# A change to a kernel

A Trainium2 kernel in raw Bass. Each change is traced through the code before it is run; then its result is given, and at the end why.

## The inputs

From the reference program:

~~~python
D_MODEL = 1024
BATCH = 1
SEQ = 256
DEPTH = 1
CHUNK = 64
N_META = 16
Q_BLOCK = 128
N_PAD = Q_BLOCK - N_META
PREFIX = N_PAD + N_META
MIX_WIDTH = D_MODEL
RET_HEADS = 4
RET_DV = (MIX_WIDTH // 2) // RET_HEADS
RET_DK = RET_DV // 2
FOX_HEADS = 8
FOX_DH = (MIX_WIDTH // 2) // FOX_HEADS
D_FF = 2816
CONV_W = 3
ROPE_BASE = 10000.0
EPS = 1e-6
NEG = -1e30
RET_QK = RET_HEADS * RET_DK
RET_V = RET_HEADS * RET_DV
FOX_W = FOX_HEADS * FOX_DH
SPLIT_POINTS = (RET_QK, 2 * RET_QK, 2 * RET_QK + RET_V, 2 * RET_QK + 2 * RET_V,
                2 * RET_QK + 2 * RET_V + FOX_W, 2 * RET_QK + 2 * RET_V + 2 * FOX_W,
                2 * RET_QK + 2 * RET_V + 3 * FOX_W)
IN_WIDTH = 2 * RET_QK + 2 * RET_V + 3 * FOX_W + FOX_HEADS
DEPTH_2 = 2
SB_HEADS = 8
SB_HEAD_DIM = 64
SB_WIDTH = SB_HEADS * SB_HEAD_DIM
CONV_CH = D_MODEL // 2
CONV_K = 31
NORM_EPS = 1e-6
LN_EPS = 1e-5
IN_SIZES = [SB_WIDTH, SB_WIDTH, SB_WIDTH, CONV_CH, CONV_CH, D_MODEL, D_MODEL]
def setup_inputs(seed=0):
    out = dict(first_inputs(seed))
    for name, value in second_inputs(seed + 1).items():
        if name != "x":
            out[name + "_2"] = value
    return out
def setup_inputs(seed=0):
    import zlib
    import numpy as np
    out = dict(_drawn_inputs(seed))
    spreads = {}
    factors = {'ret_norm_g': 5.411,
     'ffn_norm_g': 3.419,
     'conv_b': 5.02,
     'conv_b_2': 3.576,
     'conv_ln_b_2': 6.626}
    for name, (base, spread) in spreads.items():
        noise = np.random.default_rng([zlib.crc32(name.encode()), seed]).standard_normal(out[name].shape)
        drawn = base * np.exp(spread * noise) if base else spread * noise
        out[name] = __import__('jax').numpy.asarray(drawn.astype(out[name].dtype))
    for name, factor in factors.items():
        out[name] = (out[name] * factor).astype(out[name].dtype)
    return out
~~~

## The kernel

This version passes the check below. Parts that the changes do not touch are left out, as marked.

~~~python
from contextlib import ExitStack
import numpy as np
import concourse.bass as bass
from concourse import mybir
F32 = mybir.dt.float32
F32R = mybir.dt.float32r
ALU = mybir.AluOpType
ACT = mybir.ActivationFunctionType
P = 128
D = 1024
DC = D // P
SEQ, META = 256, 16
T = META + SEQ
FF = 2816
FC = FF // P
LAYERS = 2
RET_H, RET_DK, RET_DV, CHUNK = 4, 64, 128, 64
FOX_H, FOX_DH = 8, 64
SB_H, SB_DH = 8, 64
CONV_W, CONV_K = 3, 31
CC = 4
T_A, T_B = META - CONV_W + 1, META
# ... lines 23 to 32 left out
SBW, SB_SEG = 432, 144
FOX_A, FOX_B, FOX_W = slice(0, P), slice(P, 3 * P), 3 * P
FOX_MASK = FOX_W + T
FOX_LO = slice(32, 32 + FOX_H)
# ... lines 37 to 61 left out
for name, n in [("later", T), ("mask", FOX_MASK), ("dist", RETW), ("cos", T), ("sin", T), ("prob", 2 * FOX_W),
                ("probT", 2 * FOX_W), ("decay", 2 * RETW), ("qz", CC * P), ("wffg", DC * FOX_H),
                ("fbias", 1), ("lf", 3 * P), ("mx", 6), ("nmx", 4), ("rsum", 4), ("rinv", 4)]:
# ... lines 65 to 79 left out
for name, n in [("gate", 2 * (T + 2)), ("act", 2 * T), ("up", T), ("prod", 2 * T)]:
# ... lines 81 to 121 left out
FV, FQ, FK, RQ, RK, RV, RG = 0, 4, 5, 12, 14, 16, 20
ROTQ, ROTK, RET_O, RET_DECAY, RET_SQ = 0, 2, 12, 4, 8
SPARE_SUM, SPARE_MASK, SPARE_KEEP = 8, 9, 16
VV, QQ, GSB, GCV = 0, 4, 8, 16
def build(nc, hT, meta2, w8, w11, fbias, prm_d, cst1_d, cst_d, gain_d, out_d):
    ctx = ExitStack()
    with ctx:
        def sb(name, shape, dt=F32):
            return ctx.enter_context(nc.sbuf_tensor(name, shape, dt))
        def sem(name):
            return ctx.enter_context(nc.semaphore(name))
        raw = sb("raw", [P, 4, S11])
# ... lines 134 to 141 stand in the diff
        proj = sb("proj", [P, 24, T])
        vT = sb("vT", [P, 3, 512])
        scr = sb("scr", [P, SC_N])
        prm = sb("prm", [P, PRM_N])
        cst = sb("cst", [P, 4 * P + SBW])
        identr, hider = sb("identr", [P, P], F32R), sb("hider", [P, SBW], F32R)
        later_r, minus_r = sb("later_r", [P, P], F32R), sb("minus_r", [P, P], F32R)
        selr, tailr = sb("selr", [P, FOX_H], F32R), sb("tailr", [P, P], F32R)
        wffr = sb("wffr", [P, 2, DC * FOX_H], F32R)
        m2 = sb("m2", [P, DC, META])
        eps = sb("eps", [P, 3])
        tok_sum, tok_pre, tok_rec = sb("tok_sum", [P, 5]), sb("tok_pre", [P, 3]), sb("tok_rec", [P, 2])
        acc = sb("acc", [P, T])
        sq = sb("sq", [P, 2, T])
        rinv = sb("rinv", [P, T])
        gmix = sb("gmix", [P, 2 * DC])
# ... lines 158 to 181 left out
        mx, nmx, rsum, rsinv = (s1(x).rearrange("p (b n) -> p b n", b=2) for x in ("mx", "nmx", "rsum", "rinv"))
# ... lines 183 to 188 left out
        gate = s2("gate").rearrange("p (b n) -> p b n", b=2)
        actv = s2("act").rearrange("p (b n) -> p b n", b=2)
        upv = s2("up")
        prod = s2("prod").rearrange("p (b n) -> p b n", b=2)
# ... lines 193 to 199 left out
        W = [ctx.enter_context(nc.psum_tensor(f"W{i}", [P, 512], F32)) for i in range(4)]
        XP = ctx.enter_context(nc.psum_tensor("XP", [P, 2, 512], F32))
        XQ = ctx.enter_context(nc.psum_tensor("XQ", [P, 2, 512], F32))
        X = [XP[:, 0, :], XP[:, 1, :], XQ[:, 0, :], XQ[:, 1, :]]
# ... lines 204 to 207 left out
        lo_ready = [sem(f"lo_ready{j}") for j in range(4)]
        mm_done = sem("mm_done")
        evac_done = sem("evac_done")
        xh_ready, xl_ready = sem("xh_ready"), sem("xl_ready")
# ... lines 212 to 215 left out
        prod_ready, half_added = sem("prod_ready"), sem("half_added")
# ... lines 217 to 249 left out
                             "hide_ready", "tap_first", "keep_high", "keep_low"))
        ln_step, ln_sum, ln_mm, ln_cent, ln_sq, ln_sqrt, ln_rcp, ln_norm, ln_silu, s_hi, s_lo = (
            sem(x) for x in ("ln_step", "ln_sum", "ln_mm", "ln_cent", "ln_sq", "ln_sqrt", "ln_rcp", "ln_norm",
                             "ln_silu", "s_hi", "s_lo"))
        sig_ready, mix_ready, mix_hi, mix_lo = (
            sem(x) for x in ("sig_ready", "mix_ready", "mix_hi", "mix_lo"))
        h_turned, h_moved = sem("h_turned"), sem("h_moved")
        tok_mm, tok_res, tok_sq, pre_ready, tok_gain, tok_root, tok_ready, out_vector, out_scalar, out_sent = (
            sem(x) for x in ("tok_mm", "tok_res", "tok_sq", "pre_ready", "tok_gain", "tok_root", "tok_ready", "out_vector",
                             "out_scalar", "out_sent"))
        block = ctx.enter_context(nc.Block())
        def split_base(p):
            return DC * p
# ... lines 263 to 269 stand in the diff
            return (XQ[:, 0, T_A:T], XQ[:, 1, T_A:T], XP[:, 0, T_A:T], proj[:, RG + 3, T_A:])[hd]
        def ret_last(hd):
            at = (0, 0, 3 * P, T)[hd]
            return X[hd][0:T - 2 * P, at:at + 64]
        POOL_ALL, SHARED, POOL_NONE = (0, 1, 2, 3), (0, 2), ()
        def ahead(j, own, nxt):
            return (0, 3, *own) if j == 0 else (1, j - 1, *nxt)
        K8A, K8S, K8D, K11 = (S8, POOL_ALL), (S8, SHARED), (S8, POOL_NONE), (S11, SHARED)
        @block.sync
        def _(sp):
            def load(g, src, j, cols, first=False):
                if not first:
                    sp.wait_ge(hi_ready[j], g)
                    sp.wait_ge(lo_ready[j], g)
# ... lines 284 to 356 left out
        def _(pool):
            def lo(g, j, cols):
                pool.wait_ge(hi_ready[j], g + 1)
                pool.tensor_tensor(wlo[:, j, 0:cols], raw[:, j, 0:cols], whi[:, j, 0:cols].bitcast(F32),
                                   ALU.subtract).then_inc(lo_ready[j], 1)
# ... lines 362 to 422 left out
        def _(act):
            def hi(g, j, cols, first=False):
                act.wait_ge(raw_landed[j], 16 * g + 16)
                if not first:
                    act.wait_ge(mm_done, 4 * g + j - 3)
                act.activation(whi[:, j, 0:cols], raw[:, j, 0:cols], ACT.Copy).then_inc(hi_ready[j], 1)
# ... lines 429 to 431 left out
            def sqrt_stat(p, t=0, fin=False):
                act.wait_ge(stat_mm, p + 1)
                act.activation(rinv[:, t:], X[3][:, t:T], ACT.Sqrt, scale=-1.0 / D if p > 1 else 1.0 / D,
# ... lines 435 to 440 left out
            def split_x(p, m, t=0):
                act.activation(xh[:, bass.ds(m, 1), t:], h[:, bass.ds(m, 1), t:], ACT.Copy,
# ... lines 443 to 445 left out
            def ffn_up(g, f, p, own, nxt, conv=False, t=0, fin=False):
                ta = T_A if conv else t
                def group(i, own, nxt, first=False):
                    for j in range(4):
# ... lines 450 to 452 left out
                        elif j == 2:
                            hi_ahead(g + i, 3, own, nxt)
                        if j % 2 == 0 and conv:
                            act.wait_ge(evac_done, 4 * (g + i) + j + 1)
                            act.activation(actv[:, b, t:], gate[:, b, t:T], ACT.Identity,
                                           scale=prm[:, bass.ds(PRM_CW1 + CONV_W * c, 1)],
                                           bias=prm[:, bass.ds(PRM_CB1 + c, 1)]).then_inc(cv_first, 1)
                        if j % 2 == 0:
                            if conv:
                                act.wait_ge(conv_ready, c + 1)
                            else:
                                act.wait_ge(evac_done, 4 * (g + i) + j + 1)
                            act.activation(actv[:, b, t:], gate[:, b, 2 + t:T + 2], ACT.Silu).then_inc(act_ready, 1)
                        else:
                            act.wait_ge(prod_ready, FC * f + c + 1)
                            act.activation(ah[:, bass.ds(c, 1), t:], gated(b, conv, t), ACT.Copy).then_inc(ah_ready, 1)
                if p > 1:
                    round_sum(p, ta, fin)
                hi_ahead(g, 0, own, own)
                sqrt_stat(p, ta, fin)
                hi_ahead(g, 1, own, own)
                hi_ahead(g, 2, own, own)
                if fin:
                    act.wait_ge(fin_mm, 1)
                    act.activation(fin_r[:, T_B:], X[2][:, T_B:T], ACT.Sqrt, scale=1.0 / D,
# ... lines 478 to 483 left out
            def residual_tail(p, m, b, n, t):
                act.wait_ge(acc_done, 8 * p + m - 1)
                act.wait_ge(evac_done, n)
                square(p, m, b, t)
                split_x(p, m, t)
            def two_norms_tail(p, m, b, n):
                act.wait_ge(acc_done, DC * p + m - 1)
                act.wait_ge(evac_done, n)
                act.activation(sq[:, b, T_B:], h[:, bass.ds(m, 1), T_B:], ACT.Square,
# ... lines 493 to 495 left out
                act.activation(actv[:, b, T_B:], h[:, bass.ds(m, 1), T_B:], ACT.Square).then_inc(fin_sq, 1)
                act.activation(xh[:, bass.ds(m, 1), T_B:], h[:, bass.ds(m, 1), T_B:], ACT.Copy,
                               scale=gmix[:, bass.ds(m, 1)]).then_inc(xh_ready, 1)
            def meta_split(p):
                act.wait_ge(mm_done, 4 * G_DN1)
                act.wait_ge(m2_landed, 16)
                for m in range(DC):
                    act.activation(xh[:, m, 0:META], m2[:, m, :], ACT.Copy,
                                   scale=prm[:, PRM_G + DC * p + m:PRM_G + DC * p + m + 1]).then_inc(meta_hi, 1)
            def ffn_down(g, p, nxt, t=0, two_norms=False):
                def group(i, nxt):
                    for j in range(4):
# ... lines 508 to 510 left out
                        elif j % 2:
# ... lines 512 to 549 left out
            def hi_quarters(k):
                cols = slice(k * S8 // 4, (k + 1) * S8 // 4)
                act.wait_ge(half_landed, 16)
                act.activation(whi[:, 0, cols], raw[:, 0, cols], ACT.Copy).then_inc(hi_first, 1)
            def hi_part(j, half):
                cols = slice(half * S8 // 2, (half + 1) * S8 // 2)
                act.wait_ge(raw_landed[j], 16)
                act.activation(whi[:, j, cols], raw[:, j, cols], ACT.Copy).then_inc(hi_ready[j] if half else hi_first, 1)
# ... lines 558 to 569 left out
            act.wait_ge(mm_done, 1)
# ... lines 571 to 576 left out
            def values_on_tokens(b, bank):
# ... lines 578 to 580 left out
                act.activation(vT[0:r, b, :], X[bank][0:r, :], ACT.Copy).then_inc(vt_ready, 1)
            def tail_query(c):
                act.wait_ge(evac_done, FQ + 2 * c + 1)
# ... lines 584 to 614 left out
            def ret_decay(hd):
                if hd == 0:
                    act.wait_ge(c1_landed, 16)
                elif hd == 2:
# ... lines 619 to 634 left out
            for s in range(4 * N_QKV1):
                if s - 3 in FOX_AT:
                    fox_probT(FOX_AT.index(s - 3))
                if s == TURN_V + 1:
                    for b, bank in enumerate((0, 1, 3)):
                        values_on_tokens(b, bank)
# ... lines 641 to 677 left out
            act.wait_ge(evac_done, 4 * N_QKV1)
# ... lines 679 to 688 left out
            ffn_up(G_UP1, 0, 1, K8D, K11, conv=True, t=T_B)
            ffn_down(G_DN1, 2, K8S, T_B, two_norms=True)
            def mixer(g, l, p, t):
# ... lines 692 to 722 left out
                for s in range(4 * N_MIX):
# ... lines 724 to 737 left out
                    if s < G_GLU and s % 2:
                        k = s // 2
                        act.wait_ge(evac_done, 4 * g + s + 1)
# ... lines 741 to 757 left out
                    if s == LN_FROM + 2:
                        act.wait_ge(evac_done, 4 * ga - DC)
# ... lines 760 to 776 left out
                act.wait_ge(evac_done, 4 * ga)
# ... lines 778 to 827 left out
            for l in range(LAYERS):
                layer(l, T_B if l == LAYERS - 1 else 0)
        @block.vector
        def _(dve):
            def lo_ahead(g, j, own, nxt):
                dg, slot, cols, pools = ahead(j, own, nxt)
                if slot not in pools:
                    dve.wait_ge(hi_ready[slot], g + dg + 1)
                    dve.tensor_tensor(wlo[:, slot, 0:cols], raw[:, slot, 0:cols], whi[:, slot, 0:cols].bitcast(F32),
                                      ALU.subtract).then_inc(lo_ready[slot], 1)
            def norm_factor(p, t=0):
                dve.wait_ge(sqrt_ready, p + 1)
                dve.reciprocal(rinv[:, t:], rinv[:, t:]).then_inc(r_ready, 1)
            def low_sum(p, t=0):
                dve.wait_ge(sum_hi, p - 1)
                dve.tensor_tensor(sum_r[:, 1, t:], acc[:, t:], sum_r[:, 0, t:].bitcast(F32), ALU.subtract).then_inc(sum_lo, 1)
# ... lines 844 to 849 stand in the diff
                                         prm[:, bass.ds(PRM_G + 8 * p + m, 1)],
                                         xh[:, bass.ds(m, 1), t:].bitcast(F32), ALU.mult, ALU.subtract).then_inc(xl_ready, 1)
            def add_square(p, m, b, t=0, first=False):
                dve.wait_ge(sq_ready, 8 * p + m + 1)
                dve.wait_ge(acc_zero, p + 1)
                if not first:
                    dve.wait_ge(acc_done, 8 * p + m)
                src = first_square(m) if isinstance(p, int) and p == 0 else sq[:, b, t:]
                dve.tensor_tensor(acc[:, t:], acc[:, t:], src, ALU.add).then_inc(acc_done, 1)
            def residual(p, m, bank, n, slabs, coef, t):
                dve.wait_ge(mm_done, n)
                dve.scalar_tensor_tensor(h[:, bass.ds(m, 1), t:], W[bank][:, t:T], coef, h[:, bass.ds(m, 1), t:],
                                         ALU.mult, ALU.add).then_inc(evac_done, slabs)
            def residual_halves(m, bank, n, coef, r):
                dve.wait_ge(mm_done, n)
                dve.scalar_tensor_tensor(h[:, bass.ds(m, 1), T_B:], W[bank][:, 0:T - T_B], coef, h[:, bass.ds(m, 1), T_B:],
                                         ALU.mult, ALU.add).then_inc(half_added, 1)
                dve.wait_ge(half_added, DC * r + m + 1)
                dve.scalar_tensor_tensor(h[:, bass.ds(m, 1), T_B:], W[bank][:, T - T_B:], coef, h[:, bass.ds(m, 1), T_B:],
                                         ALU.mult, ALU.add).then_inc(evac_done, 2)
            def residual_tail(p, m, b, n, t):
                dve.wait_ge(evac_done, n)
                add_square(p, m, b, t)
                take_lo(p, m, t)
            def clear_sum():
                dve.memset(acc[:, :], 0.0).then_inc(acc_zero, 1)
            def turn_tokens(m):
                dve.transpose(turned[:, m, :], h[:, m, T_B:]).then_inc(h_turned, 1)
# ... lines 878 to 890 stand in the diff
                                lo_ahead(g + i, j, own, nxt)
                            dve.wait_ge(evac_done, n)
                            w = [prm[:, bass.ds(PRM_CW1 + CONV_W * c + k, 1)] for k in range(CONV_W)]
                            dve.wait_ge(cv_first, c + 1)
                            dve.scalar_tensor_tensor(actv[:, b, tb:], gate[:, b, tb + 1:T + 1], w[1], actv[:, b, tb:],
                                                     ALU.mult, ALU.add).then_inc(cv_step, 1)
                            dve.wait_ge(cv_step, c + 1)
# ... lines 898 to 905 stand in the diff
                        if not (first and j in (0, early)) and not (conv and j % 2 == 0):
                            lo_ahead(g + i, j, own, nxt)
                        if j >= 2:
                            cc = 2 * i + j - 2
                            dve.wait_ge(ah_ready, FC * f + cc + 1)
                            dve.tensor_tensor(al[:, bass.ds(cc, 1), tb:], gated(j - 2, conv, tb),
                                              ah[:, bass.ds(cc, 1), tb:].bitcast(F32), ALU.subtract).then_inc(al_ready, 1)
                if p > 1:
                    low_sum(p, ta)
                lo_ahead(g, 0, own, own)
                norm_factor(p, ta)
                lo_ahead(g, early, own, own)
                group(0, own, own, first=True)
                if fin:
                    dve.wait_ge(fin_sqrt, 1)
                    dve.reciprocal(fin_r[:, T_B:], fin_r[:, T_B:]).then_inc(fin_ready, 1)
# ... lines 922 to 930 left out
            def two_norms_tail(p, m, b, n):
                dve.wait_ge(evac_done, n)
                add_square(p, m, b, T_B)
# ... lines 934 to 937 left out
                dve.tensor_tensor(fin_acc[:, T_B:], fin_acc[:, T_B:], actv[:, b, T_B:], ALU.add).then_inc(fin_add, 1)
                dve.wait_ge(xh_ready, split_base(p) + m + 1)
                dve.scalar_tensor_tensor(xl[:, m, T_B:], h[:, m, T_B:], gmix[:, m:m + 1], xh[:, m, T_B:].bitcast(F32),
                                         ALU.mult, ALU.subtract).then_inc(xl_ready, 1)
            def meta_tokens(p):
                dve.tensor_copy(h[:, :, 0:META], m2[:, :, :]).then_inc(meta_h, 1)
                dve.wait_ge(meta_sq, 1)
                a, n = prod[:, 0, 0:DC * META], DC * META
                for k in range(2):
                    n //= 2
                    dve.tensor_tensor(a[:, 0:n], a[:, 0:n], a[:, n:2 * n], ALU.add).then_inc(meta_sq, 1)
                    dve.wait_ge(meta_sq, k + 2)
                dve.scalar_tensor_tensor(acc[:, 0:META], a[:, 0:META], (EPS - EPS * EPS) * D / P, a[:, META:2 * META],
                                         ALU.add, ALU.add).then_inc(meta_sum, 1)
                for m in range(DC):
                    dve.wait_ge(meta_hi, m + 1)
                    dve.scalar_tensor_tensor(xl[:, m, 0:META], m2[:, m, :], prm[:, PRM_G + DC * p + m:PRM_G + DC * p + m + 1],
                                             xh[:, m, 0:META].bitcast(F32), ALU.mult, ALU.subtract).then_inc(meta_lo, 1)
            def gains():
# ... lines 957 to 960 left out
                dve.tensor_scalar(gmix[:, DC:], gmix[:, DC:], EPS, None, ALU.add).then_inc(gain_step, 1)
# ... lines 962 to 965 left out
                dve.tensor_tensor(prod[:, 0, 0:DC * META].rearrange("p (k n) -> p k n", k=DC), m2[:, :, :], m2[:, :, :],
                                  ALU.mult).then_inc(meta_sq, 1)
            def ffn_down(g, p, nxt, coef, t=0, two_norms=False, fin=False):
                def group(i, nxt):
                    for j in range(4):
                        lo_ahead(g + i, j, K11, nxt)
                        if j % 2 and fin:
                            m = 2 * i + j // 2
                            gain = PRM_G + DC * G_FIRST_LAST + m
                            dve.scalar_tensor_tensor(h[:, m, T_B:], h[:, m, T_B:], prm[:, gain:gain + 1], fin_r[:, T_B:],
                                                     ALU.mult, ALU.mult).then_inc(fin_h, 1)
                            dve.wait_ge(fin_h, m + 1)
                        if j % 2 and t == T_B:
                            residual_halves(2 * i + j // 2, j - 1, 4 * (g + i) + j + 1, coef, 0)
                        elif j % 2:
# ... lines 981 to 983 left out
                        elif j % 2:
# ... lines 985 to 1006 left out
            def first_out_proj(g, p, t):
                def add(m):
# ... lines 1009 to 1016 left out
                add(0)
                lo_ahead(g, 2, K8D, K8D)
                tail(0)
                add(1)
                add(2)
                tail(1)
                add(3)
                lo_ahead(g, 3, K8D, K8D)
                tail(2)
                add(4)
                lo_ahead(g + 1, 0, K8D, K8D)
                tail(3)
                add(5)
# ... lines 1030 to 1032 left out
                add(6)
                lo_ahead(g + 1, 2, K8D, K8D)
                tail(6)
                add(7)
# ... lines 1037 to 1042 left out
            def lo_quarters(k):
                cols = slice(k * S8 // 4, (k + 1) * S8 // 4)
                dve.wait_ge(hi_first, k + 1)
                dve.tensor_tensor(wlo[:, 0, cols], raw[:, 0, cols], whi[:, 0, cols].bitcast(F32),
                                  ALU.subtract).then_inc(lo_first, 1)
            def lo_part(j, half):
                cols = slice(half * S8 // 2, (half + 1) * S8 // 2)
# ... lines 1050 to 1053 left out
                dve.tensor_tensor(wlo[:, j, cols], raw[:, j, cols], whi[:, j, cols].bitcast(F32),
                                  ALU.subtract).then_inc(lo_ready[j] if half else lo_first, 1)
# ... lines 1056 to 1073 left out
            def forget_gates():
                dve.wait_ge(ff_mm, 1)
                dve.tensor_tensor(ff_s, X[2][0:FOX_H, 0:T], rinv[0:FOX_H, :], ALU.mult).then_inc(ff_step, 1)
                dve.wait_ge(ff_step, 1)
                dve.wait_ge(fb_landed, 16)
                dve.tensor_scalar(fm_s, ff_s, fb_s, 0.0, ALU.add, ALU.min).then_inc(ff_step, 1)
# ... lines 1080 to 1083 left out
            def forget_tokens():
                dve.wait_ge(lt_mm, 1)
                dve.wait_ge(lf_zero, 1)
                for b in range(3):
                    both = X[2][0:rows(b), FOX_H * b:FOX_H * b + FOX_H].rearrange("p (r n) -> p r n", r=1)
                    dve.tensor_scalar(lf_s[0:rows(b), b, 0:5:4, :], both.to_broadcast([rows(b), 2, FOX_H]),
# ... lines 1090 to 1102 left out
            def fox_max(i):
                dve.wait_ge(fl_mm, i + 1)
                if i == TAIL:
                    dve.tensor_reduce(mx[:, 0, 0:1], X[0][:, 0:T], mybir.AxisListType.X, ALU.max).then_inc(fl_step, 1)
# ... lines 1107 to 1109 left out
                dve.tensor_reduce(mx, XP[:, :, 0:FOX_W].rearrange("p h (k n) -> p h k n", k=3), mybir.AxisListType.X,
# ... lines 1111 to 1138 left out
            def rotary_scales():
                dve.wait_ge(c1_landed, 16)
                dve.tensor_tensor(sq[:, 0, :], cos, rinv[:, :], ALU.mult).then_inc(rot_scale, 1)
                dve.tensor_tensor(sq[:, 1, :], sin, rinv[:, :], ALU.mult).then_inc(rot_scale, 1)
            def rotary(k, s, dst):
                t = first_token(s)
                a, part = W[s % 4][:, t:T], proj[:, s, t:]
                by_cos, by_sin = sq[:, 0, t:], sq[:, 1, t:]
                dve.wait_ge(mm_done, s + 1)
# ... lines 1148 to 1150 left out
                if s % 2:
                    n, w = 4 * k + 4, W[s % 4 - 1][:, t:T]
# ... lines 1153 to 1155 left out
                    dve.tensor_tensor(proj[:, dst + 1, t:], a, proj[:, s - 1, t:], ALU.add).then_inc(evac_done, 2)
# ... lines 1157 to 1173 left out
            for s in range(4 * N_QKV1):
# ... lines 1175 to 1199 left out
                else:
# ... lines 1201 to 1203 left out
                    scaled(proj[:, s, t:], s % 4, s + 1, t).then_inc(evac_done, 1)
# ... lines 1205 to 1224 left out
            ffn_up(G_UP1, 0, 1, K8D, K11, conv=True, t=T_B)
            ffn_down(G_DN1, 2, K8S, 1.0, T_B, two_norms=True)
            dve.wait_ge(zero_set, 2)
            def mixer(g, l, p, t):
                def taps(s):
                    for c, k, in_psum, before in TAPS[s]:
                        total = X[3][:, t:T]
# ... lines 1232 to 1238 left out
                        if k is None:
                            ins = dve.tensor_tensor(y[:, c, t:], total, y[:, c, t:], ALU.add)
                        elif not in_psum:
                            ins = dve.scalar_tensor_tensor(y[:, c, t:], u[:, c, k + t:k + T], w, y[:, c, t:], ALU.mult, ALU.add)
                        elif k == EARLY_TAPS + 1:
                            ins = dve.tensor_scalar(total, u[:, c, k + t:k + T], w, None, ALU.mult)
                        else:
                            ins = dve.scalar_tensor_tensor(total, u[:, c, k + t:k + T], w, total, ALU.mult, ALU.add)
                        ins.then_inc(conv_step, 1)
                def keeps(c):
                    dve.wait_ge(soft_step, 3 * (CC * l + c) + 3)
                    dve.scalar_tensor_tensor(keep, XP[:, :, 0:SBW], 0.0, keep, ALU.max, ALU.add).then_inc(keep_ready, 1)
# ... lines 1251 to 1254 left out
                for s in range(4 * N_MIX):
# ... lines 1256 to 1259 left out
                    if s == LN_FROM:
                        dve.wait_ge(conv_step, TAP_N * (l + 1))
                        dve.tensor_tensor(acc[:, t:], y[:, 0, t:], y[:, 1, t:], ALU.add).then_inc(ln_step, 1)
                        dve.tensor_tensor(sq[:, 0, t:], y[:, 2, t:], y[:, 3, t:], ALU.add).then_inc(ln_step, 1)
                        dve.wait_ge(ln_step, 5 * l + 2)
                        dve.tensor_tensor(acc[:, t:], acc[:, t:], sq[:, 0, t:], ALU.add).then_inc(ln_sum, 1)
# ... lines 1266 to 1276 left out
                    if s == LN_FROM + 4:
                        dve.wait_ge(ln_sq, CC * (l + 1))
                        dve.tensor_tensor(acc[:, t:], u[:, 0, CONV_K - 1 + t:], u[:, 1, CONV_K - 1 + t:], ALU.add).then_inc(ln_step, 1)
                        dve.tensor_tensor(sq[:, 0, t:], u[:, 2, CONV_K - 1 + t:], u[:, 3, CONV_K - 1 + t:], ALU.add).then_inc(ln_step, 1)
                        dve.wait_ge(ln_step, 5 * l + 5)
                        dve.tensor_tensor(acc[:, t:], acc[:, t:], sq[:, 0, t:], ALU.add).then_inc(ln_sum, 1)
                    if s < G_GLU:
                        c = s // 2
                        scaled(proj[:, 4 + c if s % 2 else c, :], j, n).then_inc(evac_done, 1)
                    elif s < G_V:
                        scaled(proj[:, VV + j, :], j, n).then_inc(evac_done, 1)
                    elif s < G_QK and s % 2 == 0:
                        dve.wait_ge(mm_done, n)
                        dve.scalar_tensor_tensor(proj[:, QQ + (s - G_V) // 2, t:], W[j][:, t:T], SB_DH ** -0.5, rinv[:, t:],
                                                 ALU.mult, ALU.mult).then_inc(evac_done, 1)
                    elif s < G_QK:
                        scaled(kpad[:, (s - G_V) // 2, 0:T], j, n).then_inc(evac_done, 1)
                    else:
                        scaled(proj[:, GSB + s - G_QK, t:], j, n, t).then_inc(evac_done, 1)
# ... lines 1296 to 1307 left out
                def attn_gate(j):
                    for m in (2 * j, 2 * j + 1):
                        dve.wait_ge(mm_done, 4 * ga + j + 1)
                        dve.wait_ge(sig_ready, 2 * l + 1)
                        ins = dve.tensor_tensor(proj[:, GSB + m, t:], W[m % 4][:, t:T], proj[:, GSB + m, t:], ALU.mult)
                    ins.then_inc(evac_done, 1)
# ... lines 1314 to 1332 left out
                for j in range(4):
                    for m in (2 * j, 2 * j + 1):
                        dve.wait_ge(mm_done, 4 * gb + j + 1)
                        dve.wait_ge(sig_ready, 2 * l + 2)
                        ins = dve.tensor_tensor(proj[:, GCV + m, t:], W[m % 4][:, t:T], proj[:, GCV + m, t:], ALU.mult)
                    ins.then_inc(evac_done, 1)
                    dve.wait_ge(evac_done, 4 * gb + j + 1)
                    for m in (2 * j, 2 * j + 1):
                        dve.tensor_tensor(proj[:, GSB + m, t:], proj[:, GSB + m, t:], proj[:, GCV + m, t:],
                                          ALU.add).then_inc(mix_ready, 1)
# ... lines 1343 to 1364 left out
            def token_residual(b, first, n):
                bank = X[0] if first % CC else W[2 * b + first // CC]
                part = bank[:, 0:P * n].rearrange("p (m n) -> p m n", n=P)
                own = htok[:, first:first + n, b, :]
                dve.scalar_tensor_tensor(own, part, 0.5, own, ALU.mult, ALU.add).then_inc(tok_res, 1)
# ... lines 1370 to 1377 left out
            def last_down(g):
                for n in range(LAST_SLABS - 3):
                    lo_ahead(g + n // 4, n % 4, K8S, K8S)
                    if n == LAST_HALF + 1:
                        dve.wait_ge(h_moved, 16 * 16)
                        dve.wait_ge(mm_done, 4 * g + LAST_HALF)
                        for b in range(2):
                            token_residual(b, 0, CC)
                    if n == LAST_HALF + 3:
# ... lines 1387 to 1391 left out
                        for b in range(2):
                            dve.tensor_scalar(tok_pre[:, b:b + 1], tok_sum[:, b:b + 1], 1.0 / D, EPS, ALU.mult,
                                              ALU.add).then_inc(pre_ready, 1)
# ... lines 1395 to 1402 left out
                dve.scalar_tensor_tensor(tok_pre[:, 2:3], tok_sum[:, 3:4], 1.0 / D, tok_pre[:, 1:2], ALU.mult,
                                         ALU.add).then_inc(pre_ready, 1)
# ... lines 1405 to 1408 left out
            for l in range(LAYERS):
                layer(l, T_B if l == LAYERS - 1 else 0)
        @block.tensor
        def _(pe):
            def emptied(n):
                if not (isinstance(n, int) and n <= 0):
                    pe.wait_ge(evac_done, n)
            def slab(g, j, rhs, out, at=0, start=True, stop=True, each=None, between=None):
                pe.wait_ge(lo_ready[j], g + 1)
                for k, (mh, ml) in enumerate(rhs):
                    if each is not None and k >= each[2]:
                        pe.wait_ge(each[0], each[1] + k - each[2] + 1)
                    w = slice((at + k) * P, (at + k + 1) * P)
                    pe.matmul(out, whi[:, j, w], mh, start=start and k == 0, stop=False, skip_group_check=True)
                    pe.matmul(out, whi[:, j, w], ml, start=False, stop=False, skip_group_check=True)
                    ins = pe.matmul(out, wlo[:, j, w], mh, start=False, stop=stop and k == len(rhs) - 1,
                                    skip_group_check=True)
# ... lines 1426 to 1428 left out
            def x_rhs(t=0):
                return [(xh[:, k, t:], xl[:, k, t:]) for k in range(DC)]
            def a_rhs(t=0):
                return [(ah[:, k, t:], al[:, k, t:]) for k in range(FC)]
            X_RHS = x_rhs()
            def keep_warm(n):
                for _ in range(n):
                    mm(X[0][:, 0:T], vT[:, 0, 0:P], vT[:, 0, 0:T], True)
            def stat(p, t=0):
                if p > 1:
                    if p == 2:
                        pe.wait_ge(minus_ready, 1)
                    pe.wait_ge(sum_lo, p - 1)
                    mm(X[3][:, t:T], minus_r[:, :], sum_r[:, 0, t:], True)
                    mm(X[3][:, t:T], minus_r[:, :], sum_r[:, 1, t:], False).then_inc(stat_mm, 1)
                    return
                pe.wait_ge(acc_done, 8 * p + 8)
                pe.matmul(X[3][:, t:T], ones, acc[:, t:], start=True, stop=True, skip_group_check=True).then_inc(stat_mm, 1)
# ... lines 1447 to 1454 stand in the diff
                for k in range(DC):
                    if k == STAT_AT and norm == 1:
                        stat(norm, t[0])
# ... lines 1458 to 1468 stand in the diff
                    stat(norm, t[0])
            def ffn_up(g, f, p, ta=0, tb=0, fin=False):
# ... lines 1471 to 1489 stand in the diff
                for k in range(HALF):
                    c = half * HALF + k
                    if first:
                        pe.wait_ge(al_ready, FC * f + c + 1)
                    w = slice(k * P, (k + 1) * P)
                    pe.matmul(W[out][:, 0:T - T_B], wlo[:, j, w], ah[:, c, T_B:], start=c == 0, stop=False, skip_group_check=True)
                    ins = pe.matmul(both, whi[:, j, w], ax[:, c, :, T_B:], start=False, stop=c == FC - 1, skip_group_check=True)
                return ins
            def last_down(g, f):
                def products(n, b, half, a=0, e=HALF_D):
                    out = X[0][:, 0:e - a] if a else W[2 * b + half][:, 0:e]
                    for k in range(2):
                        c = 2 * (n % LAST_HALF) + k
                        tokens = slice(T_B + P * b, T_B + P * b + P)
                        cols = slice(HALF_D * k + a, HALF_D * k + e)
                        first, last = n % LAST_HALF == 0 and k == 0, n % LAST_HALF == LAST_HALF - 1 and k == 1
                        pe.matmul(out, ah[:, c, tokens], whi[:, n % 4, cols], start=first, stop=False, skip_group_check=True)
                        pe.matmul(out, al[:, c, tokens], whi[:, n % 4, cols], start=False, stop=False, skip_group_check=True)
                        ins = pe.matmul(out, ah[:, c, tokens], wlo[:, n % 4, cols], start=False, stop=last, skip_group_check=True)
                    return ins
                def slab_ready(n):
                    pe.wait_ge(lo_ready[n % 4], g + n // 4 + 1)
                for n in range(LAST_SLABS - 2):
# ... lines 1513 to 1515 left out
                    for b in range(2):
                        if n == 0:
                            emptied(4 * g - 3 + 2 * b)
# ... lines 1519 to 1523 left out
                    ins.then_inc(mm_done, 1)
# ... lines 1525 to 1532 left out
            def ffn_down(g, f, t=0):
                def group(i, first=False):
                    for j in range(4):
                        half = j % 2
                        if half == 0:
                            emptied(4 * (g + i) + j - 3)
                        if t == T_B:
                            halves(g + i, j, f, half, j - half, first and j < 2).then_inc(mm_done, 1)
                            continue
                        slab(g + i, j, a_rhs(t)[half * HALF:(half + 1) * HALF], W[j - half][:, t:T], start=half == 0,
                             stop=half == 1, each=(al_ready, FC * f + half * HALF, 0) if first and j < 2 else None).then_inc(mm_done, 1)
# ... lines 1544 to 1546 left out
            def out_proj(g, rhs, ready, behind=(3, 3, 3, 3), t=0):
                first_pair(g, (rhs, rhs), ready, behind, t=(t, t))
                for n in range(2, 4 * N_WO):
                    project(g + n // 4, n % 4, rhs, behind=behind[n] if n < 4 else 3, t=t)
            def mm(out, lhsT, rhs, start):
                return pe.matmul(out, lhsT, rhs, start=start, stop=True, skip_group_check=True)
# ... lines 1553 to 1559 left out
            def rounded_logits(k):
                out, w = X[2][0:FOX_H, 0:T], slice(FOX_H * k, FOX_H * k + FOX_H)
                mm(out, wffr[:, 0, w], xh[:, k, :], False)
                mm(out, wffr[:, 0, w], xl[:, k, :], False)
                return mm(out, wffr[:, 1, w], xh[:, k, :], False)
            def first_slab():
                out = W[0][:, 0:T]
                forget_logits(0)
                forget_logits(1)
                for k in range(DC):
# ... lines 1570 to 1573 left out
                    if k == DC // 2:
                        pe.wait_ge(lo_ready[0], 1)
                    pe.wait_ge(xl_ready, k + 1)
                    w = slice(k * P, k * P + P)
                    pe.matmul(out, whi[:, 0, w], xh[:, k, :], start=k == 0, stop=False, skip_group_check=True)
                    pe.matmul(out, whi[:, 0, w], xl[:, k, :], start=False, stop=False, skip_group_check=True)
                    ins = pe.matmul(out, wlo[:, 0, w], xh[:, k, :], start=False, stop=k == DC - 1, skip_group_check=True)
# ... lines 1581 to 1584 left out
                ins.then_inc(mm_done, 1)
                gates.then_inc(ff_mm, 1)
            def second_slab():
                for half in range(2):
                    if half:
                        pe.wait_ge(lo_ready[1], 1)
                    else:
                        pe.wait_ge(lo_first, 3)
                    for k in range(half * DC // 2, (half + 1) * DC // 2):
                        w = slice(k * P, k * P + P)
                        pe.matmul(W[1][:, 0:T], whi[:, 1, w], xh[:, k, :], start=k == 0, stop=False, skip_group_check=True)
                        pe.matmul(W[1][:, 0:T], whi[:, 1, w], xl[:, k, :], start=False, stop=False, skip_group_check=True)
                        ins = pe.matmul(W[1][:, 0:T], wlo[:, 1, w], xh[:, k, :], start=False, stop=k == DC - 1, skip_group_check=True)
                ins.then_inc(mm_done, 1)
# ... lines 1599 to 1610 left out
            def fox_logits(c):
# ... lines 1612 to 1618 left out
                pe.wait_ge(evac_done, FK + 2 * c + 1)
# ... lines 1620 to 1626 left out
                for b, cols in enumerate((FOX_A, FOX_B)):
                    for half in range(2):
                        p = slice(64 * half, 64 * half + 64)
                        ins = mm(X[half][:, cols], q[p, P * b:P * b + P], k[p, 0:P * (b + 1)], False)
                ins.then_inc(fl_mm, 1)
            def tail_logits():
# ... lines 1633 to 1638 left out
                for c in range(CC):
                    rows = slice(32 * c, 32 * c + 32)
# ... lines 1641 to 1679 left out
            def fox_turn_v():
                pe.wait_ge(evac_done, FV + CC)
                for b, bank in enumerate((0, 1, 3)):
                    for c in range(CC):
                        ins = turn(X[bank], c, proj[:, FV + c, :], b)
                    ins.then_inc(vt_mm, 1)
            def ret_turn(hd):
                pe.wait_ge(evac_done, RV + hd + 1)
# ... lines 1688 to 1703 left out
            def ret_scores():
                pe.wait_ge(rot_ready, 2)
                pe.wait_ge(evac_done, RV)
# ... lines 1707 to 1732 left out
            for s in range(4 * N_QKV1):
                if s == 0:
                    first_slab()
                elif s == 1:
                    second_slab()
                else:
                    project(s // 4, s % 4, x_rhs(first_token(s)), t=first_token(s))
# ... lines 1740 to 1771 left out
            for c in range(4):
                emptied(4 * G_WO1 + c - 3)
                ins = slab(G_WO1, c // 2, fox, W[c][:, T_A:T], at=CC * (c % 2), stop=False)
                if c % 2:
                    ins.then_inc(mm_done, 1)
            for c in range(4):
                ins = slab(G_WO1, 2 + c // 2, ret, W[c][:, T_A:T], at=CC * (c % 2), start=False,
                           each=(ro_lo, 0, 0) if c == 0 else None)
                ins.then_inc(mm_done if c % 2 else wo_half, 1)
            for j in range(4):
                project(G_WO1 + 1, j, fox + ret, t=T_A)
            ffn_up(G_UP1, None, 1, T_A, T_B)
            ffn_down(G_DN1, 0, T_B)
            def mixer(g, l, t):
                def scores(c):
                    pe.wait_ge(evac_done, 4 * g + G_V + 2 * c + 2)
# ... lines 1788 to 1792 left out
                    for bank in range(2):
                        own = X[bank][:, 0:SBW].rearrange("p (s n) -> p s n", n=SB_SEG)[:, 0:3:2, :]
                        masks = hider[:, :].rearrange("p (s n) -> p s n", n=SB_SEG)[:, 0:3:2, :]
                        mm(own, identr[:, :], masks, True)
                    for b in range(3):
                        a, w = P * b, T - P * b
                        for bank in range(2):
                            p0 = 64 * bank
                            ins = mm(X[bank][:, SB_AT[b]:SB_AT[b] + w], kpad[p0:p0 + 64, c, a:a + P], proj[p0:p0 + 64, QQ + c, a:T], False)
                    ins.then_inc(z_mm, 1)
                def sums(c):
                    pe.wait_ge(keep_low, CC * l + c + 1)
                    tail, mid = T - 2 * P, SB_AT[0] + P
                    for part in (keep_hi, keep_lo):
                        for bank in range(2):
                            mm(X[bank][:, 0:SBW], later_r[:, :], part[:, bank, :], False)
                    if c == 0:
                        pe.wait_ge(minus_ready, 1)
                    for part in (keep_hi, keep_lo):
                        for bank in range(2):
                            mm(X[bank][:, mid:SB_AT[1]], minus_r[:, :], part[:, bank, SB_AT[1]:SBW], False)
                    for part in (keep_hi, keep_lo):
                        for bank in range(2):
                            both = X[bank][:, mid:SBW].rearrange("p (s n) -> p s n", n=SB_SEG)[:, :, P:SB_SEG]
                            last = part[:, bank, 0:tail].rearrange("p (s n) -> p s n", s=1).to_broadcast([P, 2, tail])
                            ins = mm(both, minus_r[:, :], last, False)
                    ins.then_inc(cum_mm, 1)
                def values(c):
# ... lines 1821 to 1825 left out
                    for b in range(3):
                        skip = 0 if b else t
                        for bank in range(2):
                            p0 = 64 * bank
                            ins = mm(X[2][p0:p0 + 64, P * b + skip:T], vT[:, b, P * c + p0:P * c + p0 + 64],
                                     attn[:, bank, SB_AT[b] + skip:SB_AT[b] + T - P * b], b == 0)
                    ins.then_inc(o_mm, 1)
                def turn_v():
                    pe.wait_ge(evac_done, 4 * g + G_V)
# ... lines 1835 to 1842 left out
                def branch(ga, j, rhs):
                    emptied(4 * ga + j - 1)
                    for half in range(2):
                        ins = slab(ga, j, rhs, W[(2 * j + half) % 4][:, t:T], at=CC * half)
                    ins.then_inc(mm_done, 1)
# ... lines 1848 to 1926 left out
    first = np.concatenate([later, mask, dist, np.cos(ang), np.sin(ang)], 1)
    return first.astype(np.float32), every.astype(np.float32)
def kernel(**inputs):
# ... lines 1930 to 1933 left out
    at = np.cumsum([0, 256, 256, 512, 512, 512, 512, 512])
# ... lines 1935 to 1943 left out
    for l in range(LAYERS):
        for f in ("ffn1", "ffn2"):
            up = [tiles(w, c) for c in chunk_cols(0, FC) for w in (a[f + "_w_gate_2"][l], a[f + "_w_up_2"][l])]
# ... lines 1947 to 1968 left out
    first, every = constants()
# ... lines 1970 to 1989 left out
~~~

## The check

Each version is built for the chip and then run in the instruction-level simulator with its race detector on. The run must end, and the outputs must be finite and agree with the reference within bounds. A version can fail by a data race, a semaphore race, a deadlock, NaN or inf, wrong values, a read of memory that it has not written, or a refusal by the build. The simulator fills memory that was never written with NaN and refuses most reads of bytes that still belong to an earlier tile. The race detector takes semaphore waits and drains, with what follows from them, as order. Queue order serves between TensorE's matmuls and transposes, except in the row-tile case below; on another engine it does not order a compute instruction's write after an earlier compute instruction's read, whatever the distance. It also counts as data races, when nothing orders them, two engines on one PSUM bank and 32-partition quadrant, reads included; two matmuls from different row tiles of one tiling mode into one bank and quadrant; and two Pool instructions in which different Q7 cores both read or both write the same 16 partitions, the cores being counted from each operand's start partition. A wait on an engine's compute instruction covers its earlier compute instructions. Most reads of SBUF or PSUM bytes last written under another tensor's name are refused, padding included.

## Change 1, to the kernel above

~~~diff
--- before.py
+++ after.py
@@ -134,8 +134,8 @@
         whi = sb("whi", [P, 4, S11], F32R)
         wlo = sb("wlo", [P, 4, S11], F32R)
         h = sb("h", [P, DC, T])
-        xh = sb("xh", [P, DC, T], F32R)
-        xl = sb("xl", [P, DC, T], F32R)
+        xx = sb("xx", [P, DC, 2, T], F32R)
+        xh, xl = xx[:, :, 0, :], xx[:, :, 1, :]
         ax = sb("ax", [P, FC, 2, T], F32R)
         ah, al = ax[:, :, 0, :], ax[:, :, 1, :]
         sum_r = ax[:, FC - 1, :, :]
@@ -263,7 +263,7 @@
         def first_square(m):
             return (X[0], X[1], W[3])[m % 3][:, 0:T]
         def gated(b, conv, t):
-            return prod[:, b, t:] if conv else W[2 * b + 1][:, t:T]
+            return prod[:, b, t:] if conv else W[2 * b + 1][:, 0:T - t]
         def first_token(s):
             return T_A if s in range(FQ, FK + 2 * CC - 1, 2) or RQ <= s < RK or s >= RG else 0
         def ret_silu(hd):
@@ -844,6 +844,11 @@
             def scaled(out, bank, n, t=0):
                 dve.wait_ge(mm_done, n)
                 return dve.tensor_tensor(out, W[bank][:, t:T], rinv[:, t:], ALU.mult)
+            def scaled_halves(out, total, bank, n, added):
+                dve.wait_ge(mm_done, n)
+                dve.tensor_reduce(total, W[bank][:, :].rearrange("p (s n) -> p n s", s=2), mybir.AxisListType.X, ALU.add).then_inc(half_added, 1)
+                dve.wait_ge(half_added, added)
+                return dve.tensor_tensor(out, total, rinv[:, T_B:], ALU.mult)
             def take_lo(p, m, t=0):
                 dve.wait_ge(xh_ready, split_base(p) + m + 1)
                 dve.scalar_tensor_tensor(xl[:, bass.ds(m, 1), t:], h[:, bass.ds(m, 1), t:],
@@ -878,13 +883,16 @@
             def ffn_up(g, f, p, own, nxt, conv=False, t=0, fin=False, turns=False):
                 ta, tb = T_A if conv else t, t
                 early = 2 if own[1] else 1
+                added = DC
                 def group(i, own, nxt, first=False):
                     for j in range(4):
                         b, c = j // 2, 2 * i + j // 2
                         n = 4 * (g + i) + j + 1
                         if first and j == 0:
                             dve.wait_ge(r_ready, p + 1)
-                        if j % 2 == 0:
+                        if j % 2 == 0 and ta == T_B:
+                            scaled_halves(gate[:, b, 2 + T_B:T + 2], gate[:, b, 2 + T_B:T + 2], j, n, added + 4 * i + j + 1).then_inc(evac_done, 1)
+                        elif j % 2 == 0:
                             scaled(gate[:, b, 2 + ta:T + 2], j, n, ta).then_inc(evac_done, 1)
                         if j % 2 == 0 and conv:
                             if not (first and j in (0, early)):
@@ -898,8 +906,11 @@
                             dve.scalar_tensor_tensor(gate[:, b, tb + 2:T + 2], gate[:, b, tb + 2:T + 2], w[2],
                                                      actv[:, b, tb:], ALU.mult, ALU.add).then_inc(conv_ready, 1)
                         if j % 2:
-                            up = upv[:, tb:] if conv else W[j][:, tb:T]
-                            scaled(up, j, n, tb).then_inc(evac_done, 1)
+                            up = upv[:, tb:] if conv else W[j][:, 0:T - tb]
+                            if ta == T_B:
+                                scaled_halves(up, upv[:, T_B:], j, n, added + 4 * i + j + 1).then_inc(evac_done, 1)
+                            else:
+                                scaled(up, j, n, tb).then_inc(evac_done, 1)
                             dve.wait_ge(evac_done, n)
                             dve.wait_ge(act_ready, FC * f + c + 1)
                             dve.tensor_tensor(gated(b, conv, tb), up, actv[:, b, tb:], ALU.mult).then_inc(prod_ready, 1)
@@ -1447,8 +1458,19 @@
             def project(g, j, rhs, each=None, behind=3, t=0, between=None):
                 emptied(4 * g + j - behind)
                 slab(g, j, rhs, W[j][:, t:T], each=each, between=between).then_inc(mm_done, 1)
+            def in_halves(j, k):
+                w = slice(k * P, k * P + P)
+                both = W[j][:, :].rearrange("p (s n) -> p s n", s=2)
+                pe.matmul(W[j][:, 0:T - T_B], wlo[:, j, w], xh[:, k, T_B:], start=k == 0, stop=False, skip_group_check=True)
+                return pe.matmul(both, whi[:, j, w], xx[:, k, :, T_B:], start=False, stop=k == DC - 1, skip_group_check=True)
+            def project_halves(g, j):
+                emptied(4 * g + j - 3)
+                pe.wait_ge(lo_ready[j], g + 1)
+                for k in range(DC):
+                    ins = in_halves(j, k)
+                ins.then_inc(mm_done, 1)
             STAT_AT = 5
-            def first_pair(g, rhss, each, behind=(3, 3), t=(0, 0), norm=None):
+            def first_pair(g, rhss, each, behind=(3, 3), t=(0, 0), norm=None, joined=(False, False)):
                 for j in range(2):
                     emptied(4 * g + j - behind[j])
                     pe.wait_ge(lo_ready[j], g + 1)
@@ -1458,11 +1480,14 @@
                     pe.wait_ge(each[0], each[1] + k + 1)
                     w = slice(k * P, k * P + P)
                     for j in range(2):
-                        mh, ml = rhss[j][k]
-                        out = W[j][:, t[j]:T]
-                        pe.matmul(out, whi[:, j, w], mh, start=k == 0, stop=False, skip_group_check=True)
-                        pe.matmul(out, whi[:, j, w], ml, start=False, stop=False, skip_group_check=True)
-                        ins = pe.matmul(out, wlo[:, j, w], mh, start=False, stop=k == DC - 1, skip_group_check=True)
+                        if joined[j]:
+                            ins = in_halves(j, k)
+                        else:
+                            mh, ml = rhss[j][k]
+                            out = W[j][:, t[j]:T]
+                            pe.matmul(out, whi[:, j, w], mh, start=k == 0, stop=False, skip_group_check=True)
+                            pe.matmul(out, whi[:, j, w], ml, start=False, stop=False, skip_group_check=True)
+                            ins = pe.matmul(out, wlo[:, j, w], mh, start=False, stop=k == DC - 1, skip_group_check=True)
                         if k == DC - 1:
                             ins.then_inc(mm_done, 1)
                 if norm is not None and norm > 1:
@@ -1471,19 +1496,26 @@
                 if fin:
                     pe.wait_ge(meta_lo, DC)
                     pe.wait_ge(meta_sum, 1)
-                first_pair(g, (x_rhs(ta), x_rhs(tb)), (xl_ready, split_base(p)), t=(ta, tb), norm=p)
+                joined = (ta == T_B, ta == T_B)
+                first_pair(g, (x_rhs(ta), x_rhs(tb)), (xl_ready, split_base(p)), t=(ta, tb), norm=p, joined=joined)
                 if fin:
                     pe.wait_ge(fin_add, DC)
                     mm(X[2][:, T_B:T], ones, fin_acc[:, T_B:], True).then_inc(fin_mm, 1)
                 for j in range(2, 4):
                     t = tb if j % 2 else ta
-                    project(g, j, x_rhs(t), t=t)
+                    if joined[j % 2]:
+                        project_halves(g, j)
+                    else:
+                        project(g, j, x_rhs(t), t=t)
                 with pe.Fori(1, N_UP) as i:
                     for j in range(4):
                         t = tb if j % 2 else ta
                         if j % 2 and f is not None:
                             pe.wait_ge(al_ready, FC * f + 2 * i - 1 + j // 2)
-                        project(g + i, j, x_rhs(t), t=t)
+                        if joined[j % 2]:
+                            project_halves(g + i, j)
+                        else:
+                            project(g + i, j, x_rhs(t), t=t)
             def halves(g, j, f, half, out, first):
                 pe.wait_ge(lo_ready[j], g + 1)
                 both = W[out][:, :].rearrange("p (s n) -> p s n", s=2)
~~~

### Trace

1. The hunks in order.
 - Allocation: `xh` and `xl` become views of one `xx` [P, DC, 2, T], F32R.
 - `gated`: without conv, columns `t:T` of W1/W3 become `0:T - t`.
 - New `scaled_halves`: a DVE `tensor_reduce` from a W bank, `half_added`, then a multiply by `rinv`.
 - DVE `ffn_up`: `added = DC`; the gate and up paths use the helper when `ta == T_B`; non-conv `up` is `W[j][:, 0:T - tb]`.
 - PE: `in_halves` and `project_halves`, `first_pair` gains `joined`, and `ffn_up` selects them when `ta == T_B`.

2. Storage. The two old tensors held 8*272 words each; `xx` holds 8*2*272, the same total. `xh[:, k, :]` is a 272-word contiguous run. Indexing an access pattern with `bass.ds` and then `.bitcast(F32)` is already the form of `ah[:, bass.ds(cc, 1), tb:].bitcast(F32)`, where `ah` is a slice of `ax`. Every printed use of `xh` or `xl` keeps three indices. Writes by ACT (`split_x`) and DVE (`take_lo`) land in `xx`, so the joint read has the same tensor name and the same writers. Uses in omitted lines cannot be checked.

3. Which calls change? T = 272, T_A = 14, T_B = 16. The conv call has `ta = T_A` on DVE and passes `T_A, T_B` on PE, so both sides stay on the old path. There `gated` still returns `prod`, and `up` is still `upv[:, tb:]`. For t = 0, `0:T - t` is `0:T`, unchanged. Only a non-conv call with t = 16 is new. The layers are called with `T_B if l == LAYERS - 1 else 0`, so this belongs to the last layer. Its mixer writes keys through `kpad[..., 0:T]` and values through full `proj` rows, which need the norm of all tokens, so the feed-forward before the mixer must cover token 0. That leaves the last feed-forward. The body of `layer` is omitted.

4. Matmul shapes. `W[j][:, :]` as "p (s n) -> p s n", s=2, is [P, 2, 256], and `xx[:, k, :, T_B:]` is [P, 2, 256]: 512 fp32 outputs, exactly one bank. The short matmul has 256 columns on both sides. `halves` has the same two operand forms with `ax`.

5. Does the second half accumulate stale data at k = 0? The first matmul has `start=k == 0` and writes columns 0:256. By the Trainium skill's PSUM page, its flag clears the bits of the whole 2 KiB bank and sets those of columns 0:256. The joint matmul without start then adds in 0:256 and overwrites 256:512. At k = 1..7 all bits are set and both halves add. The result is wlo·xh + whi·xh on the left and whi·xl on the right, whose sum is the old three terms. Interleaving j = 0, 1 in `first_pair` uses W0 and W1, two banks. The stat goes to X3. No group's clear touches another.

6. Operands ready on PE? In `first_pair` the `pe.wait_ge(each[0], each[1] + k + 1)` on `xl_ready` precedes each k. `take_lo` waits `xh_ready` before that increment, so both halves of `xx` are finished. The `lo_ready` waits stand at the head. `project_halves` has its own `emptied(4 * g + j - 3)` and `lo_ready[j]`, the same values as `project` with behind=3, and one `mm_done` per slab, so later counts do not shift.

7. The reduction. The read pattern is [P, 256, 2] with steps 1 and 256, all inside one bank and all 512 columns written. Axis X removes the s dimension, giving [P, 256]. Gate target: `2 + T_B : T + 2` is 18:274, 256 columns. Up target: `upv[:, T_B:]` is 16:272, 256 columns. `rinv[:, T_B:]` is 256. Both targets are fp32 SBUF, there is one PSUM input, and the output has 4-byte words. The reduce argument order matches the `mx` line.

8. Count of `half_added`. `residual_halves` increments once per m, eight in the G_DN1 down projection, the only printed call, with r = 0. Then `added = 8`. Trip 0: j = 0 waits 9, j = 1 waits 10, j = 3 waits 12. Trip 5: j = 0 waits 8 + 20 + 1 = 29 after 28 earlier increments and its own. The last trip, i = 10, j = 3, waits 52. Each wait is met by exactly the preceding reduce. All increments and waits are on DVE, in one order, so neither a second producer nor a missed count appears. A second T_B call would break this; step 3 found none.

9. Hazards inside the helper. RAW: the multiply reads `total` after the wait on the reduce. WAR in the bank: the up multiply writes `W[j][:, 0:256]` only after the reduce that read it is complete. Next, `dve.wait_ge(evac_done, n)` stands before `up` is read. For `gate`, the in-place multiply follows the same wait.

10. Can the j = 3 reduce overwrite `upv` while the j = 1 multiply still reads it? That multiply increments `evac_done`, and DVE waits for n before going on, so the read is complete. The same closes j = 3 against j = 1 of the next trip. For `gate[:, b]`, the next trip's reduce comes after `act_ready` for the earlier c was waited, so ACT's Silu has finished with it.

11. PSUM reuse. Even banks: PE waits for `evac_done` of four slabs earlier, whose increment is on the multiply after the finished reduce. Odd banks: PE also waits `al_ready, FC * f + 2 * i - 1 + j // 2`; for i = 1, j = 1 that is c = 0's `al`, the last reader of W1, and for i = 1, j = 3 it is c = 1's. ACT reads `gated` in `0:256` after `prod_ready`, and DVE subtracts after `ah_ready`, both now naming the columns that DVE wrote. No two engines meet in a bank. An old `t:T` read would have missed 16 columns, but `gated` moved on both engines.

12. `upv` is newly live in the non-conv path. Are its scratch bytes held by something else? In the printed list `up` has its own T words between `act` and `prod`. Mixer readers on ACT lie before `sqrt_ready`, which DVE waited in `norm_factor`; PE readers lie before `mm_done`; DVE's own lie before `r_ready`, waited at the first j = 0. A Pool reader is not visible. With `turns`, `turned` [P, 8, 256] is written during the same up projection; its address is in omitted lines, so overlap with `up` can be neither shown nor excluded.

13. The printed lines show no fault: flags, shapes, counts and waits agree across PE, DVE and ACT. The riskiest new access is the reduce's write to `upv`, closed against its earlier read by `dve.wait_ge(evac_done, n)`. What remains is hidden placement of `turned` and hidden uses of `xh`. The forecast is a pass.

Verdict before the run: it passes the check (chance of passing: 80 in 100).

### Result

The version passed the check. It also gave the right result on a Trainium2 chip.

## Why change 1 passed

A near version was refused by the build:

~~~text
AssertionError: tensor_tensor: in0 and in1 cannot both be in PSUM; an instruction reads at most one non-scalar input from PSUM (copy one to SBUF first)
  line 1374, in layer: ffn_up(g + L_UPB, 2 + 2 * l, p + 1, K8S, K8S, t=t, turns=True)
  line 929, in ffn_up: group(0, own, own, first=True)
  line 894, in group: scaled_halves(gate[:, b, 2 + T_B:T + 2], j, n, added + 4 * i + j + 1).then_inc(evac_done, 1)
  line 849, in scaled_halves: dve.tensor_tensor(out, W[bank][:, 0:T - T_B], W[bank][:, T - T_B:], ALU.add).then_inc(half_added, 1)
~~~

From that version to this one:

~~~diff
--- before.py
+++ after.py
@@ -845,9 +845,9 @@
                 dve.wait_ge(mm_done, n)
                 return dve.tensor_tensor(out, W[bank][:, t:T], rinv[:, t:], ALU.mult)
-            def scaled_halves(out, bank, n, added):
+            def scaled_halves(out, total, bank, n, added):
                 dve.wait_ge(mm_done, n)
-                dve.tensor_tensor(out, W[bank][:, 0:T - T_B], W[bank][:, T - T_B:], ALU.add).then_inc(half_added, 1)
+                dve.tensor_reduce(total, W[bank][:, :].rearrange("p (s n) -> p n s", s=2), mybir.AxisListType.X, ALU.add).then_inc(half_added, 1)
                 dve.wait_ge(half_added, added)
-                return dve.tensor_tensor(out, out, rinv[:, T_B:], ALU.mult)
+                return dve.tensor_tensor(out, total, rinv[:, T_B:], ALU.mult)
             def take_lo(p, m, t=0):
                 dve.wait_ge(xh_ready, split_base(p) + m + 1)
@@ -892,5 +892,5 @@
                             dve.wait_ge(r_ready, p + 1)
                         if j % 2 == 0 and ta == T_B:
-                            scaled_halves(gate[:, b, 2 + T_B:T + 2], j, n, added + 4 * i + j + 1).then_inc(evac_done, 1)
+                            scaled_halves(gate[:, b, 2 + T_B:T + 2], gate[:, b, 2 + T_B:T + 2], j, n, added + 4 * i + j + 1).then_inc(evac_done, 1)
                         elif j % 2 == 0:
                             scaled(gate[:, b, 2 + ta:T + 2], j, n, ta).then_inc(evac_done, 1)
@@ -909,5 +909,5 @@
                             up = upv[:, tb:] if conv else W[j][:, 0:T - tb]
                             if ta == T_B:
-                                scaled_halves(up, j, n, added + 4 * i + j + 1).then_inc(evac_done, 1)
+                                scaled_halves(up, upv[:, T_B:], j, n, added + 4 * i + j + 1).then_inc(evac_done, 1)
                             else:
                                 scaled(up, j, n, tb).then_inc(evac_done, 1)
~~~

The two partial sums of a slab sit side by side in one PSUM bank: `in_halves` puts wlo·xh and whi·xh in columns 0:256 and whi·xl in 256:512. DVE must add two PSUM ranges. The easy place to break is that addition.

The near version wrote it as `dve.tensor_tensor(out, W[bank][:, 0:T - T_B], W[bank][:, T - T_B:], ALU.add)`: in0 and in1 both in PSUM. The build refused it: "an instruction reads at most one non-scalar input from PSUM". The Trainium skill's PSUM page gives the same limit and says that trn2 reads a second PSUM input as zeros without error; on a chip the near version would likely have lost the whi·xl half (not run).

Here `dve.tensor_reduce(total, W[bank][:, :].rearrange("p (s n) -> p n s", s=2), mybir.AxisListType.X, ALU.add)` reads both halves as one operand, [P, 256, 2], and sums the innermost two. `total` is always SBUF: the `gate` slice for the gate, `upv[:, T_B:]` for the up projection, whose `out` is in the W bank. The following multiply then reads only SBUF, `total` and `rinv`, after `dve.wait_ge(half_added, added)`, so the reduce has finished with the bank before `up` is written into it.

The trace in hindsight. The forecast was right. Step 7 decided it: the reduce has "one PSUM input", 256 by 2 columns of one bank; step 9 closes the overwrite of the bank through `half_added`. The counts recompute: waits of 9, 29 and 52 at the first, a middle and the last trip, and 256 + 256 = 512 columns.

Step 3 inferred the changed call without the body of `layer`; the near version's message confirms that an `ffn_up` with `t=t, turns=True` reaches this path. Step 8 rested on the printed calls of `residual_halves` alone, and step 12 left open whether `turned` overlaps `up`. The simulator pass closes both for the check, and the chip run gave the right result.

To carry over. When partial sums are left side by side in one PSUM bank to save matmuls, check that each VectorE instruction joining them reads at most one non-scalar input from PSUM, such as a reduce over a rearranged view that takes both as a single operand, and that its result lands where the next instruction may read it.
